# A change to a kernel

A Trainium2 kernel in raw Bass for eight cores. Each change is traced through the code before it is run; then its result is given, and at the end why.

## The inputs

From the reference program:

~~~python
D_MODEL = 1024
BATCH = 8
SEQ = 4096
DEPTH = 1
MLSTM_HEADS = 4
MLSTM_DIM = D_MODEL
MLSTM_HEAD_DIM = MLSTM_DIM // MLSTM_HEADS
MLSTM_CHUNK = 64
CONV_WIDTH = 3
SGU_DIM = D_MODEL
SGU_GROUPS = 8
SGU_GROUP_DIM = SGU_DIM // SGU_GROUPS
SGU_CHUNK = 128
FF_DIM = 4 * D_MODEL
N_BRANCH = 2
N_GATE_ROWS = 4
F_BIAS_LO = 3.0
F_BIAS_HI = 6.0
EPS = 1e-6
IN_SIZES = (2 * MLSTM_DIM, MLSTM_DIM, MLSTM_DIM, SGU_DIM, SGU_DIM, N_BRANCH * D_MODEL, N_GATE_ROWS * MLSTM_HEADS)
D_IN = 2 * MLSTM_DIM + MLSTM_DIM + MLSTM_DIM + SGU_DIM + SGU_DIM + N_BRANCH * D_MODEL + N_GATE_ROWS * MLSTM_HEADS
kernel_name = 'hybrid_mlstm_sgu_block'
def setup_inputs(seed: int = 0) -> dict:
    key = jax.random.key(seed)
    ks = jax.random.split(key, 20)
    D = D_MODEL
    H = MLSTM_HEADS
    nrm = jax.random.normal
    f32 = jnp.float32
    x = nrm(ks[0], (BATCH, SEQ, D), f32)
    c = nrm(ks[1], (BATCH, D), f32)
    w_ada = nrm(ks[2], (DEPTH, D, 6 * D), f32) * (0.5 * D ** -0.5)
    b_ada = 0.01 * nrm(ks[3], (DEPTH, 6 * D), f32)
    norm1_g = 1.0 + 0.01 * nrm(ks[4], (DEPTH, D), f32)
    norm2_g = 1.0 + 0.01 * nrm(ks[5], (DEPTH, D), f32)
    w_in = nrm(ks[6], (DEPTH, D, D_IN), f32) * D ** -0.5
    f_lin = jnp.linspace(F_BIAS_LO, F_BIAS_HI, H, dtype=f32)
    zeros_h = jnp.zeros((H,), f32)
    b_if = jnp.stack([zeros_h, f_lin, zeros_h, f_lin])[None] + 0.1 * nrm(ks[7], (DEPTH, N_GATE_ROWS, H), f32)
    conv_w = nrm(ks[8], (DEPTH, CONV_WIDTH, 2 * MLSTM_DIM), f32) * CONV_WIDTH ** -0.5
    conv_b = 0.01 * nrm(ks[9], (DEPTH, 2 * MLSTM_DIM), f32)
    mh_g = 1.0 + 0.01 * nrm(ks[10], (DEPTH, MLSTM_DIM), f32)
    ln_v_g = 1.0 + 0.01 * nrm(ks[11], (DEPTH, SGU_DIM), f32)
    ln_v_b = 0.01 * nrm(ks[12], (DEPTH, SGU_DIM), f32)
    w_s = nrm(ks[13], (DEPTH, SGU_GROUPS, SGU_CHUNK, SGU_CHUNK), f32) * SGU_CHUNK ** -0.5
    b_s = 1.0 + 0.1 * nrm(ks[14], (DEPTH, SGU_GROUPS, SGU_CHUNK), f32)
    w_out = nrm(ks[15], (DEPTH, D, D), f32) * D ** -0.5
    w1 = nrm(ks[16], (DEPTH, D, FF_DIM), f32) * D ** -0.5
    w2 = nrm(ks[17], (DEPTH, FF_DIM, D), f32) * FF_DIM ** -0.5
    normf_g = 1.0 + 0.01 * nrm(ks[18], (D,), f32)
    return {'x': x, 'c': c, 'w_ada': w_ada, 'b_ada': b_ada, 'norm1_g': norm1_g, 'norm2_g': norm2_g,
            'w_in': w_in, 'b_if': b_if, 'conv_w': conv_w, 'conv_b': conv_b, 'mh_g': mh_g,
            'ln_v_g': ln_v_g, 'ln_v_b': ln_v_b, 'w_s': w_s, 'b_s': b_s, 'w_out': w_out,
            'w1': w1, 'w2': w2, 'normf_g': normf_g}
~~~

## The kernel

This version passes the check below. Parts that the changes do not touch are left out, as marked.

~~~python
import numpy as np
import ml_dtypes
from contextlib import ExitStack
import concourse.bass as bass
import concourse.mybir as mybir
from concourse.bass_utils import run_bass_kernel_spmd
F32 = mybir.dt.float32
BF16 = mybir.dt.bfloat16
ALU = mybir.AluOpType
AF = mybir.ActivationFunctionType
D = 1024
S = 4096
NT = 32
DIN = 8208
EPS = 1e-6
ARENA_WORDS = 52992
ENGS = ["pe", "act", "dve", "pool", "sp"]
class Res:
    __slots__ = ("name", "lw", "rd")
    def __init__(self, name):
        self.name = name
        self.lw = None
        self.rd = []
class DSem:
    __slots__ = ("handle", "n", "last")
    def __init__(self, handle):
        self.handle = handle
        self.n = 0
        self.last = None
class Op:
    __slots__ = ("eng", "fn", "deps", "gid", "seg", "signal", "dsem", "dval", "count", "occ", "lat",
                 "pos", "fin", "nrem", "succ", "rdy", "waits", "is_bar", "line", "soft", "_excl", "rank")
SYNC_LAT = 0.35
class Sched:
    def __init__(self):
        self.all = []
        self.res = {}
        self.seg = 0
        self.by_rank = set()
        self.lead = 0
    def R(self, *key):
        r = self.res.get(key)
        if r is None:
            r = Res(key)
            self.res[key] = r
        return r
    def op(self, eng, fn, reads=(), writes=(), dsem=None, occ=0.3, lat=None):
        o = Op()
        o.eng = eng
        o.fn = fn
        o.gid = len(self.all)
        o.rank = o.gid - self.lead
        o.seg = self.seg
        o.signal = False
        o.dsem = dsem
        o.dval = 0
        o.count = 0
        o.occ = occ
        o.lat = occ if lat is None else lat
        o.is_bar = False
        import sys as _sys
        f_ = _sys._getframe(1)
        while f_.f_code.co_name != "build_program" and f_.f_back is not None and f_.f_code.co_name not in ("chunk_pair", "prep_part", "p2_proj", "ffn1"):
            f_ = f_.f_back
        o.line = f_.f_lineno
        deps = {}
        soft = set()
        hard = set()
        def add(d, is_soft=False):
            if d is not None and d.seg == o.seg:
                deps[d.gid] = d
                (soft if is_soft else hard).add(d.gid)
        excl = [r for r in reads if r.name[0] == "bank" and r not in writes]
        if excl:
            reads = [r for r in reads if r.name[0] != "bank"]
        for r in reads:
            add(r.lw)
        for w in writes:
            add(w.lw)
            for rr in w.rd:
                add(rr)
        for w in excl:
            lw = w.lw
            if lw is not None:
                add(lw, is_soft=(lw.eng == eng and w in getattr(lw, "_excl", ())))
            for rr in w.rd:
                add(rr)
        o._excl = excl
        writes = list(writes) + excl
        if dsem is not None:
            add(dsem.last, is_soft=True)
            dsem.n += 1
            o.dval = 16 * dsem.n
            dsem.last = o
        o.soft = soft - hard
        o.deps = list(deps.values())
        for r in reads:
            if r.rd and r.rd[-1].seg != o.seg:
                r.rd = []
            r.rd.append(o)
        for w in writes:
            w.lw = o
            w.rd = []
        self.all.append(o)
        return o
    def barrier(self):
        self.seg += 1
    def schedule(self):
        import heapq
        nseg = self.seg + 1
        segs = [[] for _ in range(nseg)]
        for o in self.all:
            segs[o.seg].append(o)
        order = {e: [] for e in ENGS}
        for si, ops in enumerate(segs):
            for o in ops:
                o.succ = []
                o.nrem = len(o.deps)
                o.rdy = 0.0
            for o in ops:
                for d in o.deps:
                    d.succ.append(o)
            urgent = si in self.by_rank
            ready = {e: [] for e in ENGS}
# ... lines 125 to 179 left out
        for e in ENGS:
            seen = {}
            for o in order[e]:
# ... lines 183 to 197 left out
                for key, (val, d) in need.items():
                    seen[key] = val
                    if d.dsem is None:
                        d.signal = True
                    o.waits.append(d)
        for e in ENGS:
            c = 0
# ... lines 205 to 209 left out
def build_program(debug=False, stop_after=99):
    nc = bass.Bass("TRN2", target_bir_lowering=False)
    SCH = Sched()
    R = SCH.R
    def din(name, shape, dt=F32):
        return nc.dram_tensor(name, list(shape), dt, kind="ExternalInput").ap()
    x = din("x", [S, D])
    c_b = din("c_b", [128, 8])
    w_ada = din("w_ada", [D, 6 * D])
    b_ada = din("b_ada", [1, 6 * D])
    n1gb = din("n1gb", [128, D])
    n2gp = din("n2gp", [128, 8])
    w_in = din("w_in", [D, DIN])
    bifb = din("bifb", [128, 512])
    cwp = din("cwp", [128, 48])
    cbp = din("cbp", [128, 16])
    mhgb = din("mhgb", [128, D])
    lngb = din("lngb", [128, D])
    lnbb = din("lnbb", [128, D])
    wsT = din("wsT", [128, 1024])
    bsp = din("bsp", [128, 8])
# ... lines 231 to 234 left out
    cmask = din("cmask", [128, 640])
    identb = din("identb", [128, 128], BF16)
    out = nc.dram_tensor("out", [S, D], F32, kind="ExternalOutput").ap()
    sk = "ExternalOutput" if debug else "Internal"
    mod_d = nc.dram_tensor("mod_d", [6 * D], F32, kind=sk).ap()
    mix_d = nc.dram_tensor("mix_d", [S, D], BF16, kind=sk).ap()
    hf_d = [nc.dram_tensor(f"hf{j}_d", [S, 256], F32, kind=sk).ap() for j in range(2)]
    wq_d = [nc.dram_tensor(f"wq{j}_d", [128, 8, 768], BF16, kind=sk).ap() for j in range(4)]
    wg_d = [nc.dram_tensor(f"wg{j}_d", [128, 8, 512], BF16, kind=sk).ap() for j in range(4)]
    mixa_d = nc.dram_tensor("mixa_d", [S, D], BF16, kind=sk).ap()
    x1_d = nc.dram_tensor("x1_d", [S, D], F32, kind=sk).ap()
    es = ExitStack()
    with es:
        arena = es.enter_context(nc.sbuf_tensor("arena", [128, ARENA_WORDS], F32))
        ps_all = es.enter_context(nc.psum_tensor("ps", [128, 4096], F32))[:, :]
        banks = [ps_all[:, i * 512:(i + 1) * 512] for i in range(8)]
        esem = {e: es.enter_context(nc.semaphore(f"sem_{e}")) for e in ENGS}
        nsem = [0]
        def new_dsem():
            nsem[0] += 1
            return DSem(es.enter_context(nc.semaphore(f"dsem{nsem[0]}")))
        ptr = [0]
        def alloc(shape, dt=F32):
            n = 1
            for s_ in shape[1:]:
                n *= s_
            nb = n * (4 if dt == F32 else 2)
            nb = (nb + 31) // 32 * 32
            off = ptr[0]
            ptr[0] += nb
            assert (ptr[0] <= top[0] or off >= top[0]) and ptr[0] <= ARENA_WORDS * 4, ("arena overflow", ptr[0], top[0])
            ap = arena[:, off // 4:(off + nb) // 4]
            if dt != F32:
                ap = ap.bitcast(dt)
            ap = ap[:, 0:n]
            if len(shape) == 3:
                ap = ap.rearrange("p (a b) -> p a b", a=shape[1], b=shape[2])
            return ap
        top = [ARENA_WORDS * 4]
        def alloc_top(shape, dt=F32):
            n = 1
            for s_ in shape[1:]:
                n *= s_
            nb = (n * (4 if dt == F32 else 2) + 31) // 32 * 32
            top[0] -= nb
            save = ptr[0]
            ptr[0] = top[0]
            ap = alloc(shape, dt)
            ptr[0] = save
            return ap
        def bank_bf(i):
            return banks[i][:, :].bitcast(BF16)
        def PB(i):
            return R("bank", i)
        def nfree(ap):
            n = 1
            for s_ in ap.shape[1:]:
                n *= s_
            return n
        def E(eng, fn, reads=(), writes=(), occ=0.3):
            return SCH.op(eng, fn, reads, writes, occ=occ)
        def DMA(q, o_ap, i_ap, reads, writes, sem, **kw):
            if q == "pool":
                sem = new_dsem()
            nbytes = nfree(o_ap) * o_ap.shape[0] * (4 if o_ap.dtype == F32 else 2)
            return SCH.op(q, lambda e, o_ap=o_ap, i_ap=i_ap, kw=kw: e.dma_start(out=o_ap, in_=i_ap, **kw),
                          reads, writes, dsem=sem, occ=0.4 if q == "sp" else 1.5, lat=3.0 + nbytes / (200e3 if q == 'sp' else 120e3))
        def MMG(items, reads, writes):
            def fn(e, items=items):
                ins = None
                for (o_, l_, r_, st, sp) in items:
                    ins = e.matmul(o_, l_, r_, start=st, stop=sp)
                return ins
            t = 0.0
            for (o_, l_, r_, st, sp) in items:
                t += max(64, nfree(r_)) * 0.000417 * (4 if l_.dtype == F32 else 1) + 0.0025
            return SCH.op("pe", fn, reads, writes, occ=t, lat=t + 0.15)
        def TRG(items, reads, writes):
            def fn(e, items=items):
                ins = None
                for (o_, i_) in items:
                    ins = e.transpose(o_, i_, ident)
                return ins
            t = 0.065 * len(items)
            return SCH.op("pe", fn, reads, writes, occ=t, lat=t + 0.15)
        def ACTF(o_, i_, func, reads, writes, eng="act", **kw):
            t = 0.17 + nfree(o_) * 0.000833 + (0.19 if "accum_out" in kw else 0.0)
            t += 0.093 * sum(not isinstance(kw.get(n_, 1.0), float) for n_ in ("scale", "bias"))
            return SCH.op("act", lambda e, o_=o_, i_=i_, func=func, kw=kw: e.activation(o_, i_, func, **kw),
                          reads, writes, occ=t)
        def vcost(eng, o_):
            if eng == "dve":
                return 0.16 if nfree(o_) < 16 else 0.18 + nfree(o_) * 0.00104
            return 0.15 + nfree(o_) * 0.0022
        def TS(eng, o_, i_, s1, s2, op0, op1, reads, writes):
            t = vcost(eng, o_) if eng == "dve" else 0.2 + nfree(o_) * 0.0012
            if op1 is None:
                return E(eng, lambda e, o_=o_, i_=i_: e.tensor_scalar(o_, i_, s1, None, op0), reads, writes, t)
            return E(eng, lambda e, o_=o_, i_=i_: e.tensor_scalar(o_, i_, s1, s2, op0, op1), reads, writes, t)
        def TT(eng, o_, a_, b_, op, reads, writes):
            return E(eng, lambda e, o_=o_, a_=a_, b_=b_, op=op: e.tensor_tensor(o_, a_, b_, op), reads, writes,
                     0.6 if op == ALU.pow else vcost(eng, o_))
        def STT(o_, a_, sc, b_, op0, op1, reads, writes):
            return E("dve", lambda e, o_=o_, a_=a_, sc=sc, b_=b_, op0=op0, op1=op1:
                     e.scalar_tensor_tensor(o_, a_, sc, b_, op0, op1), reads, writes, vcost("dve", o_))
        def RSTD(ve_ap, out_ap, r_in, r_out):
            return TT("pool", out_ap, ve_ap, neghalf[:, 0:1], ALU.pow, [r_in, RC], [r_out])
        csem = new_dsem()
        RC = R("consts")
        ident = alloc([128, 128], BF16)
        cm = alloc([128, 640])
        maskF = cm[:, 0:128]
        maskB = cm[:, 128:256]
        ones = cm[:, 256:384]
        maskFq = cm[:, 384:512]
        maskBq = cm[:, 512:640]
        neghalf = alloc([128, 8])
        cB = alloc([128, 8])
        bifs = alloc([128, 512])
        cws = alloc([128, 48])
        cbs = alloc([128, 16])
        bss = alloc([128, 8])
        n2gs = alloc([128, 8])
        for (dst, src) in [(ident, identb), (cm, cmask), (cB, c_b), (bifs, bifb), (cws, cwp), (cbs, cbp),
                           (bss, bsp), (n2gs, n2gp)]:
            DMA("sp", dst, src, [], [RC], csem)
        E("pool", lambda e: e.memset(neghalf, -0.5), [], [RC])
        hT = alloc([128, 8, S], BF16)
        base_persist = ptr[0]
        def RH(i):
            return R("hT", i)
        cact = alloc([128, 8])
        csig = alloc([128, 8])
        bada_s = alloc([1, 6 * D])
        NW0 = 4
        rowb = [alloc([1, 512]) for _ in range(NW0)]
        wst = [alloc([128, 8, 512]) for _ in range(NW0)]
        wst_sem = [new_dsem() for _ in range(NW0)]
        row_sem = [new_dsem() for _ in range(NW0)]
        DMA("sp", bada_s[0:1, :], b_ada[0:1, :], [], [RC], csem)
        ACTF(cact, cB, AF.Silu, [RC], [R("cact")])
        RMOD = R("mod_d")
        for nb in range(12):
            b = nb % NW0
            DMA("sp", wst[b], w_ada[:, nb * 512:(nb + 1) * 512].rearrange("(kc p) n -> p kc n", p=128),
                [], [R("wst", b)], wst_sem[b])
            MMG([(banks[b][0:1, 0:512], cact[:, kc:kc + 1], wst[b][:, kc, :], kc == 0, kc == 7) for kc in range(8)],
                [R("cact"), R("wst", b)], [PB(b)])
            TT("dve", rowb[b][0:1, :], banks[b][0:1, 0:512], bada_s[0:1, nb * 512:(nb + 1) * 512], ALU.add,
               [PB(b), RC], [R("rowb", b)])
            DMA("sp", mod_d[nb * 512:(nb + 1) * 512].rearrange("(o n) -> o n", o=1), rowb[b][0:1, :],
                [R("rowb", b)], [RMOD], row_sem[b])
        SCH.barrier()
        ptr[0] = base_persist
        wsgu = alloc([128, 8, 3072], BF16)
        wsgu_sem = new_dsem()
        RW = R("lnc")
        RWs = [R("wsgu", 0), R("wsgu", 1)]
        wss = alloc([128, 8, 128], BF16)
        def p2_weight_loads(after):
            DMA("pool", wsgu[:, :, 0:2048], w_in[:, 4096:6144].rearrange("(kc p) n -> p kc n", p=128), after, [RWs[0]], None)
            DMA("pool", wsgu[:, :, 2048:3072], w_in[:, 7168:8192].rearrange("(kc p) n -> p kc n", p=128), after, [RWs[1]], None)
            DMA("pool", wss, wsT.rearrange("p (g q) -> p g q", g=8), after, [R("wss")], None)
        lgs = alloc([128, D])
        lbs = alloc([128, D])
        DMA("sp", lgs, lngb, [], [RW], wsgu_sem)
        DMA("sp", lbs, lnbb, [], [RW], wsgu_sem)
        base_p2w = ptr[0]
        A1b = alloc([128, D])
        B1b = alloc([128, D])
        tln = alloc([128, D])
        n1s = tln
        p1sem = new_dsem()
        DMA("sp", n1s, n1gb, [], [R("p1c")], p1sem)
        DMA("sp", A1b, mod_d[1024:2048].partition_broadcast(128), [RMOD], [R("p1c")], p1sem)
        DMA("sp", B1b, mod_d[0:1024].partition_broadcast(128), [RMOD], [R("p1c")], p1sem)
        STT(A1b, A1b, 1.0, n1s, ALU.add, ALU.mult, [R("p1c")], [R("A1b")])
        NXB = 2
        xb = [alloc([128, D]) for _ in range(NXB)]
        xsem = [new_dsem() for _ in range(NXB)]
        junk = alloc([128, D], BF16)
        ss = alloc([128, 64])
        t1 = [alloc([128, D])]
        xh = [alloc([128, D], BF16)] * 2
        def phase1_tile(i):
            k3, k2 = i % NXB, i % 2
            DMA("sp", xb[k3], x[i * 128:(i + 1) * 128, :], [], [R("xb", k3)], xsem[k3])
            ACTF(junk, xb[k3], AF.Square, [R("xb", k3)], [R("junk"), R("ss", i)], accum_out=ss[:, i:i + 1])
            TS("dve", ss[:, 32 + i:33 + i], ss[:, i:i + 1], 1.0 / D, EPS, ALU.mult, ALU.add, [R("ss", i)], [R("ve", i)])
            RSTD(ss[:, 32 + i:33 + i], ss[:, i:i + 1], R("ve", i), R("rs", i))
            STT(t1[0], xb[k3], ss[:, i:i + 1], A1b, ALU.mult, ALU.mult, [R("xb", k3), R("rs", i), R("A1b")], [R("t1", 0)])
            TT("dve", xh[k2], t1[0], B1b, ALU.add, [R("t1", 0), R("p1c")], [R("xh", 0)])
            TRG([(bank_bf(7)[:, kc * 128:(kc + 1) * 128], xh[k2][:, kc * 128:(kc + 1) * 128]) for kc in range(8)],
                [R("xh", 0), RC], [PB(7)])
            ACTF(hT[:, :, i * 128:(i + 1) * 128], bank_bf(7).rearrange("p (a b) -> p a b", a=8, b=128), AF.Copy,
                 [PB(7)], [RH(i)])
        wg = alloc_top([128, 8, 16], BF16)
        DMA("pool", wg, w_in[:, 8192:8208].rearrange("(kc p) n -> p kc n", p=128), [], [R("wg")], None)
        precast = []
        for h in range(4):
            for j, c0 in enumerate((0, 1024, 2048)):
                precast.append((wq_d[h][:, :, j * 256:(j + 1) * 256], c0 + h * 256, R("wq_d", h, j)))
        for h in range(4):
            for j, c0 in enumerate((3072, 6144)):
                precast.append((wg_d[h][:, :, j * 256:(j + 1) * 256], c0 + h * 256, R("wg_d", h, j)))
        def cast_weights(i):
            if 8 <= i < 8 + len(precast):
                dst, c0, rr = precast[i - 8]
                DMA("pool", dst, w_in[:, c0:c0 + 256].rearrange("(kc p) n -> p kc n", p=128), [R("ss", i)], [rr], None)
        sg = [alloc([128, D])]
        gu = [alloc([128, D]) for _ in range(2)]
        gv = [alloc([128, D]) for _ in range(2)]
        vn = [alloc([128, D], BF16)] * 2
        yb = alloc([128, D])
        mxb = [alloc([128, D], BF16)] * 2
        mxb_sem = [new_dsem()] * 2
        st2 = alloc([128, 32 * 16])
        def RM(i):
            return R("mix_d", i)
        def p2_proj(i):
            for g in range(6):
                MMG([(banks[g][:, 0:512], hT[:, kc, i * 128:(i + 1) * 128], wsgu[:, kc, g * 512:(g + 1) * 512],
                      kc == 0, kc == 7) for kc in range(8)], [RH(i)] + RWs, [PB(g)])
        phase1_tile(0)
        phase1_tile(1)
        p2_weight_loads([R("ss", 1)])
        p2_proj(0)
        for i in range(NT):
            k = i % 2
            sb = i * 16
            if i + 2 < NT:
                phase1_tile(i + 2)
                cast_weights(i + 2)
            def act_u():
                for hh in range(2):
                    cs = slice(hh * 512, (hh + 1) * 512)
                    ACTF(gu[k][:, cs], banks[hh][:, :], AF.Gelu, [PB(hh)], [R("gu", k, hh)])
            def act_v():
                for hh in range(2):
                    cs = slice(hh * 512, (hh + 1) * 512)
                    ACTF(gv[k][:, cs], banks[2 + hh][:, :], AF.Gelu, [PB(2 + hh)], [R("gv", k, hh)])
                    E("dve", lambda e, o_=st2[:, sb + hh * 6:sb + hh * 6 + 6], i_=gv[k][:, cs]: e.bn_stats(o_, i_),
                      [R("gv", k, hh)], [R("st2", i, hh)])
            def act_m():
                for hh in range(2):
                    cs = slice(hh * 512, (hh + 1) * 512)
                    ACTF(sg[0][:, cs], banks[4 + hh][:, :], AF.Sigmoid, [PB(4 + hh)], [R("sg", 0, hh)])
            if i % 2 == 0:
                act_u(); act_v(); act_m()
            else:
                act_m(); act_v(); act_u()
            if i + 1 < NT:
                p2_proj(i + 1)
            E("dve", lambda e, o_=st2[:, sb + 12:sb + 14], i_=st2[:, sb:sb + 12]: e.bn_aggr(o_, i_),
              [R("st2", i, 0), R("st2", i, 1)], [R("mv", i)])
            TS("dve", st2[:, sb + 14:sb + 15], st2[:, sb + 13:sb + 14], EPS, None, ALU.add, None,
               [R("mv", i)], [R("ve2", i)])
            RSTD(st2[:, sb + 14:sb + 15], st2[:, sb + 15:sb + 16], R("ve2", i), R("rs2", i))
            STT(tln, gv[k], st2[:, sb + 12:sb + 13], lgs, ALU.subtract, ALU.mult,
                [R("gv", k, 0), R("gv", k, 1), R("mv", i), RW], [R("tln")])
            STT(vn[k], tln, st2[:, sb + 15:sb + 16], lbs, ALU.mult, ALU.add, [R("tln"), R("rs2", i), RW], [R("vn", 0)])
            for rnd in range(2):
                bk = 6
                MMG([(banks[bk][:, (g8 % 4) * 128:(g8 % 4 + 1) * 128], wss[:, g8, :], vn[k][:, g8 * 128:(g8 + 1) * 128],
                      True, True) for g8 in range(4 * rnd, 4 * rnd + 4)], [R("vn", 0), R("wss")], [PB(bk)])
                for g8 in range(4 * rnd, 4 * rnd + 4):
                    gs = slice(g8 * 128, (g8 + 1) * 128)
                    STT(yb[:, gs], banks[bk][:, (g8 % 4) * 128:(g8 % 4 + 1) * 128], bss[:, g8:g8 + 1], gu[k][:, gs],
                        ALU.add, ALU.mult, [PB(bk), RC, R("gu", k, g8 // 4)], [R("yb", g8)])
            TT("pool", mxb[k], yb, sg[0], ALU.mult,
               [R("yb", g8) for g8 in range(8)] + [R("sg", 0, 0), R("sg", 0, 1)], [R("mxb", 0)])
            DMA("sp", mix_d[i * 128:(i + 1) * 128, :], mxb[k], [R("mxb", 0)], [RM(i)], mxb_sem[k])
        SCH.barrier()
        ptr[0] = base_persist
        if stop_after <= 2:
            return finish(nc, SCH, esem, None)
        gsc = {nm: alloc([128, 128]) for nm in ["uF", "sF", "uB", "sB"]}
        wvi = alloc([128, 256])
        base_heads = ptr[0]
        G = alloc([128, 32, 16])
        SPf = alloc([128, 128])
        SPb = alloc([128, 128])
        tmpe = alloc([128, 128])
        RG = R("gates")
        for i in range(NT):
            MMG([(banks[0][:, i * 16:(i + 1) * 16], hT[:, kc, i * 128:(i + 1) * 128], wg[:, kc, :], kc == 0, kc == 7)
                 for kc in range(8)], [RH(i), R("wg")], [PB(0)])
        TT("dve", G.rearrange("p a b -> p (a b)"), banks[0][:, :], bifs, ALU.add, [PB(0), RC], [RG])
        for (SPx, c0, key) in [(SPf, 4, "SPf"), (SPb, 12, "SPb")]:
            ACTF(tmpe.rearrange("p (a b) -> p a b", a=32, b=4), G[:, :, c0:c0 + 4], AF.Exp, [RG], [R("tmpe")], scale=-1.0)
            ACTF(SPx, tmpe, AF.Ln, [R("tmpe")], [R(key)], bias=1.0)
        MMG([(banks[1][:, 0:128], maskF, SPf, True, True)], [R("SPf"), RC], [PB(1)])
        MMG([(banks[1][:, 128:256], maskB, SPb, True, True)], [R("SPb"), RC], [PB(1)])
        MMG([(banks[1][:, 256:384], ones, SPf, True, True)], [R("SPf"), RC], [PB(1)])
        MMG([(banks[1][:, 384:512], ones, SPb, True, True)], [R("SPb"), RC], [PB(1)])
        RGS = R("gsc")
        ACTF(gsc["sF"], banks[1][:, 256:384], AF.Exp, [PB(1)], [RGS], scale=-1.0)
        ACTF(gsc["sB"], banks[1][:, 384:512], AF.Exp, [PB(1)], [RGS], scale=-1.0)
        TT("dve", tmpe.rearrange("p (a b) -> p a b", a=32, b=4), banks[1][:, 0:128].rearrange("p (a b) -> p a b", a=32, b=4),
           G[:, :, 0:4], ALU.add, [PB(1), RG, R("SPf"), R("SPb")], [R("tmpe")])
        ACTF(gsc["uF"], tmpe, AF.Exp, [R("tmpe")], [RGS])
        TT("dve", tmpe.rearrange("p (a b) -> p a b", a=32, b=4), banks[1][:, 128:256].rearrange("p (a b) -> p a b", a=32, b=4),
           G[:, :, 8:12], ALU.add, [PB(1), RG, RGS], [R("tmpe")])
        ACTF(gsc["uB"], tmpe, AF.Exp, [R("tmpe")], [RGS])
        for ci, nm in enumerate(["F", "B"]):
# ... lines 540 to 546 left out
        ptr[0] = base_heads
        NS = 10
# ... lines 549 to 573 left out
        NSM = 8
        sml = alloc([128, NSM * 8])
        E("pool", lambda e: e.memset(halo, 0.0), [], [R("halo", c_) for c_ in range(4)])
        def RHF(hh_, i):
            return R("hf_d", hh_ % 2, i)
        def load_qkv(h):
            DMA("sp", wqkv, wq_d[h], [R("wq_d", h, j) for j in range(3)], [R("wqkv")], wqkv_sem)
        def load_og(h):
            DMA("sp", wog, wg_d[h], [R("wg_d", h, j) for j in range(2)], [R("wog")], wog_sem)
            DMA("sp", mhs[h % 2], mhgb[:, h * 256:(h + 1) * 256], [], [R("mhs", h % 2)], mhs_sem[h % 2])
        free_slots = list(range(NS))
        slot_of = {}
        BQ = [0, 1]
        BV, BOG, BN, BD = 2, 3, {"F": 4, "B": 5}, 6
        qctr = [0]
        def conv_w(h, ct):
            return (0 if ct < 2 else 8) + h * 2 + (ct % 2)
# ... lines 591 to 602 left out
        def prep_qk(h, b, ct):
# ... lines 604 to 609 left out
            RA = R("acc", a)
# ... lines 611 to 619 left out
            else:
                ACTF(kTb[b % 2][:, ct - 2, :], ac, AF.Silu, [RA, RC], [R("kT", b % 2, ct - 2)], bias=cbs[:, cti:cti + 1])
        def prep_v(h, b, pr):
            sl = slot_of[(h, b)]
            for j in range(2):
# ... lines 625 to 636 left out
        def prep_s(h, b):
# ... lines 638 to 652 left out
            ACTF(ktS[sl].rearrange("p a b -> p (a b)"), bank_bf(BV), AF.Copy, [PB(BV)], [R("kt", sl)])
        def prep_part(h, b, m):
            if m == 0:
                if b == 0:
# ... lines 657 to 708 left out
        def chunk_pair(hF, iF, hB, iB):
# ... lines 710 to 713 left out
            RSM = R("sml", t % NSM)
            if hF is not None:
                recur("F", hF, iF)
            if hB is not None:
                bsl = slice(iB * 128, (iB + 1) * 128)
                k3 = t % 3
                DMA("sp", hfi[k3], hf_d[hB % 2][bsl, :], [RHF(hB, iB)], [R("hfi", k3)], hfi_sem[k3])
# ... lines 721 to 723 left out
                RT = R("tg", k2)
# ... lines 725 to 749 left out
                DMA("sp", hf_d[hF % 2][fsl, :], hfo[k2], [R("hfo", k2)], [RHF(hF, iF)], hfo_sem[k2])
# ... lines 751 to 759 left out
                DMA("sp", mixa_d[bsl, hB * 256:(hB + 1) * 256], mxo[k2], [R("mxo", k2)], [R("mixa_d", iB, hB)], mxo_sem[k2])
# ... lines 761 to 777 left out
        ptr[0] = 0
        if stop_after <= 3:
            return finish(nc, SCH, esem, None)
        ptr[0] = base_persist - 8 * S * 2
        top[0] = ARENA_WORDS * 4
# ... lines 783 to 787 left out
        RWO = R("wo")
        RWF = R("wf")
# ... lines 790 to 803 left out
        DMA("sp", g1s, mod_d[2048:3072].partition_broadcast(128), [RMOD], [RWO], wosem)
        DMA("sp", g2s, mod_d[5120:6144].partition_broadcast(128), [RMOD], [RWF], wfsem)
        DMA("sp", nfs, nfgb, [], [RWF], wfsem)
        DMA("sp", A2p, mod_d[4096:5120].rearrange("(c p) -> p c", p=128), [RMOD], [RWF], wfsem,
            allow_slow_non_contiguous=True)
        DMA("sp", B2p, mod_d[3072:4096].rearrange("(c p) -> p c", p=128), [RMOD], [RWF], wfsem,
            allow_slow_non_contiguous=True)
# ... lines 811 to 822 left out
        def RX1(i):
            return R("x1_d", i)
# ... lines 825 to 828 left out
            DMA("sp", mxi[k3], mix_d[ts_, :], [RM(i)], [R("mxi", k3)], mxi_sem[k3])
            DMA("sp", xi[k3], x[ts_, :], [], [R("xi", k3)], xi_sem[k3])
            DMA("sp", mai[k3], mixa_d[ts_, :], [R("mixa_d", i, hh_) for hh_ in range(4)], [R("mai", k3)], mai_sem[k3])
# ... lines 832 to 842 left out
            DMA("sp", x1_d[ts_, :], x1o[k], [R("x1o", k)], [RX1(i)], x1o_sem[k])
        SCH.barrier()
        ptr[0] = base_p4
# ... lines 846 to 858 left out
        NG = S // 256
        for g in range(NG):
# ... lines 861 to 865 left out
                DMA("sp", xg[kg][:, s_, :], x1_d[ts_, :], [RX1(i)], [R("xg", kg, s_)], xg_sem[kg][s_])
# ... lines 867 to 877 left out
            rh2 = [R("h2T", kg, 0), R("h2T", kg, 1)]
            def ffn1(ft):
                bk = ft % 3
                MMG([(banks[bk][:, 0:256], w1s[:, kc, ft * 128:(ft + 1) * 128], h2T[kg][:, kc, :], kc == 0, kc == 7)
                     for kc in range(8)], rh2 + RW1, [PB(bk)])
# ... lines 883 to 911 left out
                out_ops.append(DMA("sp", out[ts_, :], tf[s_], [R("tf", s_, 0), R("tf", s_, 1)], [R("out", i)], ob_sem[s_]))
        return finish(nc, SCH, esem, out_ops)
def finish(nc, SCH, esem, out_ops):
    order = SCH.schedule()
    def replay(e, h):
        for o in order[e]:
            for d in o.waits:
                if d.dsem is not None:
                    h.wait_ge(d.dsem.handle, d.dval)
                else:
                    h.wait_ge(esem[d.eng], d.count)
            if o.fn is None:
                if o.signal:
                    h.nop().then_inc(esem[e], 1)
                continue
            ins = o.fn(h)
            if o.dsem is not None:
                ins.then_inc(o.dsem.handle, 16)
            elif o.signal:
                ins.then_inc(esem[e], 1)
    with nc.Block() as block:
        @block.tensor
        def _(h):
            replay("pe", h)
        @block.scalar
        def _(h):
            replay("act", h)
        @block.vector
        def _(h):
            replay("dve", h)
        @block.gpsimd
        def _(h):
            replay("pool", h)
        @block.sync
        def _(h):
            replay("sp", h)
    return nc
def host_inputs(b, x, c, w_ada, b_ada, norm1_g, norm2_g, w_in, b_if, conv_w, conv_b, mh_g,
                ln_v_g, ln_v_b, w_s, b_s, w_out, w1, w2, normf_g):
    f = np.float32
    def bc(v):
        return np.ascontiguousarray(np.broadcast_to(np.asarray(v, f).reshape(1, -1), (128, v.size)))
# ... lines 954 to 956 left out
    cm = np.concatenate([mF, mB, np.ones((128, 128), f), mF / 16.0, mB / 16.0], axis=1)
    cw = np.asarray(conv_w[0], f)
    cwp = np.ascontiguousarray(cw.reshape(3, 16, 128).transpose(2, 1, 0).reshape(128, 48))
    cbp = np.ascontiguousarray(np.asarray(conv_b[0], f).reshape(16, 128).T)
# ... lines 961 to 983 left out
def kernel(**inputs):
    inputs = {k: np.asarray(v) for k, v in inputs.items()}
    nc = build_program()
    in_maps = [host_inputs(b, **inputs) for b in range(8)]
    res = run_bass_kernel_spmd(nc, in_maps, core_ids=list(range(8)))
    return np.stack([np.asarray(r["out"], dtype=np.float32) for r in res.results], axis=0)
~~~

## The check

Each version is built for the chip and then run in the instruction-level simulator with its race detector on. The run must end, and the outputs must be finite and agree with the reference within bounds. A version can fail by a data race, a semaphore race, a deadlock, NaN or inf, wrong values, a read of memory that it has not written, or a refusal by the build. The simulator fills memory that was never written with NaN and refuses most reads of bytes that still belong to an earlier tile.

## Change 1, to the kernel above

~~~diff
--- before.py
+++ after.py
@@ -38,6 +38,7 @@
         self.seg = 0
         self.by_rank = set()
         self.lead = 0
+        self.consts = []
     def R(self, *key):
         r = self.res.get(key)
         if r is None:
@@ -60,7 +61,7 @@
         o.is_bar = False
         import sys as _sys
         f_ = _sys._getframe(1)
-        while f_.f_code.co_name != "build_program" and f_.f_back is not None and f_.f_code.co_name not in ("chunk_pair", "prep_part", "p2_proj", "ffn1"):
+        while f_.f_code.co_name != "build_program" and f_.f_back is not None and f_.f_code.co_name not in ("chunk_pair", "prep_part", "p2_proj", "p2_gates", "norm1_a", "norm1_b", "norm1_t", "mod_part", "mod_load", "ffn1"):
             f_ = f_.f_back
         o.line = f_.f_lineno
         deps = {}
@@ -73,6 +74,8 @@
         excl = [r for r in reads if r.name[0] == "bank" and r not in writes]
         if excl:
             reads = [r for r in reads if r.name[0] != "bank"]
+        if any(r.name[0] == "consts" for r in reads):
+            reads = list(reads) + self.consts
         for r in reads:
             add(r.lw)
         for w in writes:
@@ -103,6 +106,16 @@
             w.rd = []
         self.all.append(o)
         return o
+    def alias(self, old, new):
+        prev = []
+        for key in old:
+            r = self.R(*key)
+            prev += ([r.lw] if r.lw is not None else []) + r.rd
+        prev = list({o.gid: o for o in prev}.values())
+        for key in new:
+            r = self.R(*key)
+            assert r.lw is None and not r.rd, key
+            r.rd = list(prev)
     def barrier(self):
         self.seg += 1
     def schedule(self):
@@ -299,7 +312,7 @@
             nbytes = nfree(o_ap) * o_ap.shape[0] * (4 if o_ap.dtype == F32 else 2)
             return SCH.op(q, lambda e, o_ap=o_ap, i_ap=i_ap, kw=kw: e.dma_start(out=o_ap, in_=i_ap, **kw),
                           reads, writes, dsem=sem, occ=0.4 if q == "sp" else 1.5, lat=3.0 + nbytes / (200e3 if q == 'sp' else 120e3))
-        def MMG(items, reads, writes):
+        def MMG(items, reads, writes, share=1):
             def fn(e, items=items):
                 ins = None
                 for (o_, l_, r_, st, sp) in items:
@@ -308,6 +321,7 @@
             t = 0.0
             for (o_, l_, r_, st, sp) in items:
                 t += max(64, nfree(r_)) * 0.000417 * (4 if l_.dtype == F32 else 1) + 0.0025
+            t /= share
             return SCH.op("pe", fn, reads, writes, occ=t, lat=t + 0.15)
         def TRG(items, reads, writes):
             def fn(e, items=items):
@@ -339,7 +353,6 @@
                      e.scalar_tensor_tensor(o_, a_, sc, b_, op0, op1), reads, writes, vcost("dve", o_))
         def RSTD(ve_ap, out_ap, r_in, r_out):
             return TT("pool", out_ap, ve_ap, neghalf[:, 0:1], ALU.pow, [r_in, RC], [r_out])
-        csem = new_dsem()
         RC = R("consts")
         ident = alloc([128, 128], BF16)
         cm = alloc([128, 640])
@@ -355,81 +368,120 @@
         cbs = alloc([128, 16])
         bss = alloc([128, 8])
         n2gs = alloc([128, 8])
-        for (dst, src) in [(ident, identb), (cm, cmask), (cB, c_b), (bifs, bifb), (cws, cwp), (cbs, cbp),
-                           (bss, bsp), (n2gs, n2gp)]:
-            DMA("sp", dst, src, [], [RC], csem)
+        for n, (dst, src) in enumerate([(ident, identb), (cm, cmask), (cB, c_b), (bifs, bifb), (cws, cwp), (cbs, cbp),
+                           (bss, bsp), (n2gs, n2gp)]):
+            SCH.consts.append(R("const", n))
+            DMA("sp", dst, src, [], [R("const", n)], new_dsem())
         E("pool", lambda e: e.memset(neghalf, -0.5), [], [RC])
         hT = alloc([128, 8, S], BF16)
         base_persist = ptr[0]
         def RH(i):
             return R("hT", i)
-        cact = alloc([128, 8])
-        csig = alloc([128, 8])
-        bada_s = alloc([1, 6 * D])
-        NW0 = 4
-        rowb = [alloc([1, 512]) for _ in range(NW0)]
-        wst = [alloc([128, 8, 512]) for _ in range(NW0)]
-        wst_sem = [new_dsem() for _ in range(NW0)]
-        row_sem = [new_dsem() for _ in range(NW0)]
-        DMA("sp", bada_s[0:1, :], b_ada[0:1, :], [], [RC], csem)
-        ACTF(cact, cB, AF.Silu, [RC], [R("cact")])
+        SCH.by_rank.add(SCH.seg)
         RMOD = R("mod_d")
-        for nb in range(12):
-            b = nb % NW0
-            DMA("sp", wst[b], w_ada[:, nb * 512:(nb + 1) * 512].rearrange("(kc p) n -> p kc n", p=128),
-                [], [R("wst", b)], wst_sem[b])
-            MMG([(banks[b][0:1, 0:512], cact[:, kc:kc + 1], wst[b][:, kc, :], kc == 0, kc == 7) for kc in range(8)],
-                [R("cact"), R("wst", b)], [PB(b)])
-            TT("dve", rowb[b][0:1, :], banks[b][0:1, 0:512], bada_s[0:1, nb * 512:(nb + 1) * 512], ALU.add,
-               [PB(b), RC], [R("rowb", b)])
-            DMA("sp", mod_d[nb * 512:(nb + 1) * 512].rearrange("(o n) -> o n", o=1), rowb[b][0:1, :],
-                [R("rowb", b)], [RMOD], row_sem[b])
-        SCH.barrier()
-        ptr[0] = base_persist
-        wsgu = alloc([128, 8, 3072], BF16)
-        wsgu_sem = new_dsem()
-        RW = R("lnc")
-        RWs = [R("wsgu", 0), R("wsgu", 1)]
+        G = alloc_top([128, 32, 16])
+        wsgu = [alloc([128, 8, 512], BF16) for _ in range(6)]
         wss = alloc([128, 8, 128], BF16)
-        def p2_weight_loads(after):
-            DMA("pool", wsgu[:, :, 0:2048], w_in[:, 4096:6144].rearrange("(kc p) n -> p kc n", p=128), after, [RWs[0]], None)
-            DMA("pool", wsgu[:, :, 2048:3072], w_in[:, 7168:8192].rearrange("(kc p) n -> p kc n", p=128), after, [RWs[1]], None)
-            DMA("pool", wss, wsT.rearrange("p (g q) -> p g q", g=8), after, [R("wss")], None)
         lgs = alloc([128, D])
         lbs = alloc([128, D])
-        DMA("sp", lgs, lngb, [], [RW], wsgu_sem)
-        DMA("sp", lbs, lnbb, [], [RW], wsgu_sem)
-        base_p2w = ptr[0]
         A1b = alloc([128, D])
         B1b = alloc([128, D])
-        tln = alloc([128, D])
-        n1s = tln
-        p1sem = new_dsem()
-        DMA("sp", n1s, n1gb, [], [R("p1c")], p1sem)
-        DMA("sp", A1b, mod_d[1024:2048].partition_broadcast(128), [RMOD], [R("p1c")], p1sem)
-        DMA("sp", B1b, mod_d[0:1024].partition_broadcast(128), [RMOD], [R("p1c")], p1sem)
-        STT(A1b, A1b, 1.0, n1s, ALU.add, ALU.mult, [R("p1c")], [R("A1b")])
-        NXB = 2
+        NXB = 3
         xb = [alloc([128, D]) for _ in range(NXB)]
         xsem = [new_dsem() for _ in range(NXB)]
-        junk = alloc([128, D], BF16)
+        xh = [alloc([128, D], BF16) for _ in range(2)]
         ss = alloc([128, 64])
-        t1 = [alloc([128, D])]
-        xh = [alloc([128, D], BF16)] * 2
-        def phase1_tile(i):
-            k3, k2 = i % NXB, i % 2
-            DMA("sp", xb[k3], x[i * 128:(i + 1) * 128, :], [], [R("xb", k3)], xsem[k3])
-            ACTF(junk, xb[k3], AF.Square, [R("xb", k3)], [R("junk"), R("ss", i)], accum_out=ss[:, i:i + 1])
+        st2 = alloc([128, 4 * 16])
+        wg = alloc([128, 8, 16], BF16)
+        cact = alloc([128, 8])
+        bh = alloc([128, 8])
+        bada = alloc([128, 512])
+        row = alloc([128, 512])
+        wst = alloc([128, 8, 512])
+        base_mod = ptr[0]
+        bsem = new_dsem()
+        msem = new_dsem()
+        wasem = [new_dsem() for _ in range(8)]
+        wst2 = wst.rearrange("p a b -> p (a b)")
+        wad = [wsgu[4 + j].bitcast(F32).rearrange("p a b -> p (a b)") for j in range(2)]
+        wad += [wst2[:, 0:2048], wst2[:, 2048:4096]] + [alloc([128, 2048]) for _ in range(4)]
+        n1s = lgs
+        for j in range(4):
+            DMA("sp", bada[32 * j:32 * j + 1, :], b_ada[0:1, j * 512:(j + 1) * 512], [], [R("bada")], new_dsem())
+        ACTF(cact, cB, AF.Silu, [RC], [R("cact")])
+        def load_x(i):
+            DMA("sp", xb[i % NXB], x[i * 128:(i + 1) * 128, :], [], [R("xb", i % NXB)], xsem[i % NXB])
+        for kc in range(8):
+            DMA("sp", wad[kc], w_ada[kc * 128:(kc + 1) * 128, 0:2048], [], [R("wad", kc)], wasem[kc])
+            if kc == 1:
+                load_x(0)
+                DMA("sp", n1s, n1gb, [], [R("lgs")], msem)
+        load_x(1)
+        def p2_weight_loads():
+            for n, g in enumerate((2, 3, 0, 1, 4, 5)):
+                c0 = 4096 + g * 512 if g < 4 else 7168 + (g - 4) * 512
+                DMA("pool", wsgu[g], w_in[:, c0:c0 + 512].rearrange("(kc p) n -> p kc n", p=128),
+                    [R("wad", 4)] if n == 0 else [], [R("wsgu", g)], None)
+                if n == 2:
+                    DMA("pool", wss, wsT.rearrange("p (g q) -> p g q", g=8), [], [R("wss")], None)
+                    DMA("pool", wg, w_in[:, 8192:8208].rearrange("(kc p) n -> p kc n", p=128), [], [R("wg")], None)
+        for kc in range(8):
+            MMG([(banks[0][32 * j:32 * j + 1, 0:512], cact[:, kc:kc + 1], wad[kc][:, j * 512:(j + 1) * 512], kc == 0, kc == 7)
+                 for j in range(4)], [R("cact"), R("wad", kc)], [PB(0)], share=3)
+            if kc == 4:
+                for j in range(2):
+                    SCH.alias([("wad", j)], [("wsgu", 4 + j)])
+                p2_weight_loads()
+        lnsem = new_dsem()
+        for j in range(4):
+            pr = slice(32 * j, 32 * j + 1)
+            TT("dve", row[pr, :], banks[0][pr, :], bada[pr, :], ALU.add, [PB(0), R("bada")], [R("row", j)])
+            MMG([(banks[1 + j][:, 0:512], ones[pr, 0:128], row[pr, :], True, True)], [R("row", j), RC], [PB(1 + j)])
+        for j in range(2):
+            cs = slice(j * 512, (j + 1) * 512)
+            ACTF(B1b[:, cs], banks[1 + j][:, :], AF.Copy, [PB(1 + j)], [R("B1b")])
+            STT(A1b[:, cs], banks[3 + j][:, :], 1.0, n1s[:, cs], ALU.add, ALU.mult, [PB(3 + j), R("lgs")], [R("A1b")])
+        DMA("sp", lgs, lngb, [R("B1b"), R("A1b")], [R("lgs")], lnsem)
+        DMA("sp", lbs, lnbb, [], [R("lbs")], new_dsem())
+        def norm1_a(i):
+            k3 = i % NXB
+            ACTF(xh[i % 2], xb[k3], AF.Square, [R("xb", k3)], [R("xh", i % 2), R("ss", i)], accum_out=ss[:, i:i + 1])
             TS("dve", ss[:, 32 + i:33 + i], ss[:, i:i + 1], 1.0 / D, EPS, ALU.mult, ALU.add, [R("ss", i)], [R("ve", i)])
             RSTD(ss[:, 32 + i:33 + i], ss[:, i:i + 1], R("ve", i), R("rs", i))
-            STT(t1[0], xb[k3], ss[:, i:i + 1], A1b, ALU.mult, ALU.mult, [R("xb", k3), R("rs", i), R("A1b")], [R("t1", 0)])
-            TT("dve", xh[k2], t1[0], B1b, ALU.add, [R("t1", 0), R("p1c")], [R("xh", 0)])
+        def norm1_b(i):
+            k3, k2 = i % NXB, i % 2
+            e = "dve" if i == 0 else "pool"
+            ACTF(xb[k3], xb[k3], AF.Copy, [R("xb", k3), R("rs", i)], [R("xb", k3)], scale=ss[:, i:i + 1])
+            TT(e, xb[k3], xb[k3], A1b, ALU.mult, [R("xb", k3), R("A1b")], [R("xb", k3)])
+            TT(e, xh[k2], xb[k3], B1b, ALU.add, [R("xb", k3), R("B1b")], [R("xh", k2)])
+        def norm1_t(i):
+            k2 = i % 2
             TRG([(bank_bf(7)[:, kc * 128:(kc + 1) * 128], xh[k2][:, kc * 128:(kc + 1) * 128]) for kc in range(8)],
-                [R("xh", 0), RC], [PB(7)])
+                [R("xh", k2), RC], [PB(7)])
             ACTF(hT[:, :, i * 128:(i + 1) * 128], bank_bf(7).rearrange("p (a b) -> p a b", a=8, b=128), AF.Copy,
                  [PB(7)], [RH(i)])
-        wg = alloc_top([128, 8, 16], BF16)
-        DMA("pool", wg, w_in[:, 8192:8208].rearrange("(kc p) n -> p kc n", p=128), [], [R("wg")], None)
+        norm1_a(0)
+        load_x(2)
+        norm1_a(1)
+        norm1_b(0)
+        norm1_t(0)
+        norm1_b(1)
+        norm1_t(1)
+        norm1_a(2)
+        load_x(3)
+        SCH.alias([("wad", kc) for kc in range(2, 8)],
+                  [("sg", k, hh) for k in range(2) for hh in range(2)] + [("gu", k, hh) for k in range(2) for hh in range(2)]
+                  + [("gv", k, hh) for k in range(2) for hh in range(2)] + [("vn", k) for k in range(2)]
+                  + [("mxb",), ("wst",)])
+        ptr[0] = base_mod
+        gu = [alloc([128, D]) for _ in range(2)]
+        gv = [alloc([128, D]) for _ in range(2)]
+        sg = [alloc([128, D]) for _ in range(2)]
+        vn = [alloc([128, D], BF16) for _ in range(2)]
+        mxb = [alloc([128, D], BF16)] * 2
+        mxb_sem = [new_dsem()] * 2
+        TS("dve", wss, wss, 0.5, None, ALU.mult, None, [R("wss")], [R("wss")])
+        TS("dve", bh, bss, 0.5, None, ALU.mult, None, [RC], [R("bh")])
         precast = []
         for h in range(4):
             for j, c0 in enumerate((0, 1024, 2048)):
@@ -441,85 +493,97 @@
             if 8 <= i < 8 + len(precast):
                 dst, c0, rr = precast[i - 8]
                 DMA("pool", dst, w_in[:, c0:c0 + 256].rearrange("(kc p) n -> p kc n", p=128), [R("ss", i)], [rr], None)
-        sg = [alloc([128, D])]
-        gu = [alloc([128, D]) for _ in range(2)]
-        gv = [alloc([128, D]) for _ in range(2)]
-        vn = [alloc([128, D], BF16)] * 2
-        yb = alloc([128, D])
-        mxb = [alloc([128, D], BF16)] * 2
-        mxb_sem = [new_dsem()] * 2
-        st2 = alloc([128, 32 * 16])
+        wst_sem = new_dsem()
+        b2sem = new_dsem()
+        rowsem = new_dsem()
+        def mod_load(n):
+            c0 = 2048 + n * 512
+            DMA("sp", wst, w_ada[:, c0:c0 + 512].rearrange("(kc p) n -> p kc n", p=128), [R("ss", 3 + 3 * n)], [R("wst")], wst_sem)
+            for j in range(4):
+                DMA("sp", bada[32 * j:32 * j + 1, 0:128], b_ada[0:1, c0 + j * 128:c0 + (j + 1) * 128], [], [R("bada")], b2sem)
+        def mod_part(n):
+            c0 = 2048 + n * 512
+            MMG([(banks[6][32 * j:32 * j + 1, 0:128], cact[:, kc:kc + 1], wst[:, kc, j * 128:(j + 1) * 128], kc == 0, kc == 7)
+                 for kc in range(8) for j in range(4)], [R("cact"), R("wst")], [PB(6)], share=3)
+            for j in range(4):
+                pr = slice(32 * j, 32 * j + 1)
+                TT("dve", row[pr, 0:128], banks[6][pr, 0:128], bada[pr, 0:128], ALU.add,
+                   [PB(6), R("bada")], [R("row", j)])
+                DMA("sp", mod_d[c0 + j * 128:c0 + (j + 1) * 128].rearrange("(o n) -> o n", o=1), row[pr, 0:128],
+                    [R("row", j)], [RMOD], rowsem)
         def RM(i):
             return R("mix_d", i)
+        RG = R("gates")
         def p2_proj(i):
-            for g in range(6):
-                MMG([(banks[g][:, 0:512], hT[:, kc, i * 128:(i + 1) * 128], wsgu[:, kc, g * 512:(g + 1) * 512],
-                      kc == 0, kc == 7) for kc in range(8)], [RH(i)] + RWs, [PB(g)])
-        phase1_tile(0)
-        phase1_tile(1)
-        p2_weight_loads([R("ss", 1)])
+            for g in (2, 3, 0, 1, 4, 5):
+                MMG([(banks[g][:, 0:512], hT[:, kc, i * 128:(i + 1) * 128], wsgu[g][:, kc, :],
+                      kc == 0, kc == 7) for kc in range(8)], [RH(i), R("wsgu", g)], [PB(g)])
+        def p2_gates(i):
+            MMG([(banks[6][:, 0:16], hT[:, kc, i * 128:(i + 1) * 128], wg[:, kc, :], kc == 0, kc == 7)
+                 for kc in range(8)], [RH(i), R("wg")], [PB(6)])
+            TT("dve", G[:, i, :], banks[6][:, 0:16], bifs[:, i * 16:(i + 1) * 16], ALU.add, [PB(6), RC], [RG])
         p2_proj(0)
         for i in range(NT):
             k = i % 2
-            sb = i * 16
+            sb = (i % 4) * 16
             if i + 2 < NT:
-                phase1_tile(i + 2)
-                cast_weights(i + 2)
-            def act_u():
-                for hh in range(2):
-                    cs = slice(hh * 512, (hh + 1) * 512)
-                    ACTF(gu[k][:, cs], banks[hh][:, :], AF.Gelu, [PB(hh)], [R("gu", k, hh)])
-            def act_v():
-                for hh in range(2):
-                    cs = slice(hh * 512, (hh + 1) * 512)
-                    ACTF(gv[k][:, cs], banks[2 + hh][:, :], AF.Gelu, [PB(2 + hh)], [R("gv", k, hh)])
-                    E("dve", lambda e, o_=st2[:, sb + hh * 6:sb + hh * 6 + 6], i_=gv[k][:, cs]: e.bn_stats(o_, i_),
-                      [R("gv", k, hh)], [R("st2", i, hh)])
-            def act_m():
-                for hh in range(2):
-                    cs = slice(hh * 512, (hh + 1) * 512)
-                    ACTF(sg[0][:, cs], banks[4 + hh][:, :], AF.Sigmoid, [PB(4 + hh)], [R("sg", 0, hh)])
-            if i % 2 == 0:
-                act_u(); act_v(); act_m()
-            else:
-                act_m(); act_v(); act_u()
+                norm1_b(i + 2)
+            if i + 3 < NT:
+                norm1_a(i + 3)
+                cast_weights(i + 3)
+            if i + 4 < NT:
+                load_x(i + 4)
+            for hh in range(2):
+                cs = slice(hh * 512, (hh + 1) * 512)
+                ACTF(gv[k][:, cs], banks[2 + hh][:, :], AF.Gelu, [PB(2 + hh)], [R("gv", k, hh)])
+                E("dve", lambda e, o_=st2[:, sb + hh * 6:sb + hh * 6 + 6], i_=gv[k][:, cs]: e.bn_stats(o_, i_),
+                  [R("gv", k, hh)], [R("st2", i % 4, hh)], 0.7)
+            for hh in range(2):
+                cs = slice(hh * 512, (hh + 1) * 512)
+                ACTF(gu[k][:, cs], banks[hh][:, :], AF.Gelu, [PB(hh)], [R("gu", k, hh)])
+            for hh in range(2):
+                cs = slice(hh * 512, (hh + 1) * 512)
+                ACTF(sg[k][:, cs], banks[4 + hh][:, :], AF.Tanh, [PB(4 + hh)], [R("sg", k, hh)], scale=0.5)
+            p2_gates(i)
             if i + 1 < NT:
                 p2_proj(i + 1)
+            if i % 3 == 1 and i < 24:
+                mod_load(i // 3)
+            if i % 3 == 0 and 3 <= i < 27:
+                mod_part(i // 3 - 1)
             E("dve", lambda e, o_=st2[:, sb + 12:sb + 14], i_=st2[:, sb:sb + 12]: e.bn_aggr(o_, i_),
-              [R("st2", i, 0), R("st2", i, 1)], [R("mv", i)])
+              [R("st2", i % 4, 0), R("st2", i % 4, 1)], [R("mv", i % 4)])
             TS("dve", st2[:, sb + 14:sb + 15], st2[:, sb + 13:sb + 14], EPS, None, ALU.add, None,
-               [R("mv", i)], [R("ve2", i)])
-            RSTD(st2[:, sb + 14:sb + 15], st2[:, sb + 15:sb + 16], R("ve2", i), R("rs2", i))
-            STT(tln, gv[k], st2[:, sb + 12:sb + 13], lgs, ALU.subtract, ALU.mult,
-                [R("gv", k, 0), R("gv", k, 1), R("mv", i), RW], [R("tln")])
-            STT(vn[k], tln, st2[:, sb + 15:sb + 16], lbs, ALU.mult, ALU.add, [R("tln"), R("rs2", i), RW], [R("vn", 0)])
+               [R("mv", i % 4)], [R("ve2", i % 4)])
+            RSTD(st2[:, sb + 14:sb + 15], st2[:, sb + 15:sb + 16], R("ve2", i % 4), R("rs2", i % 4))
+            rgv = [R("gv", k, 0), R("gv", k, 1)]
+            STT(gv[k], gv[k], st2[:, sb + 12:sb + 13], lgs, ALU.subtract, ALU.mult, rgv + [R("mv", i % 4), R("lgs")], rgv)
+            STT(vn[k], gv[k], st2[:, sb + 15:sb + 16], lbs, ALU.mult, ALU.add, rgv + [R("rs2", i % 4), R("lbs")], [R("vn", k)])
+            if i + 2 < NT:
+                norm1_t(i + 2)
             for rnd in range(2):
-                bk = 6
-                MMG([(banks[bk][:, (g8 % 4) * 128:(g8 % 4 + 1) * 128], wss[:, g8, :], vn[k][:, g8 * 128:(g8 + 1) * 128],
-                      True, True) for g8 in range(4 * rnd, 4 * rnd + 4)], [R("vn", 0), R("wss")], [PB(bk)])
+                MMG([(banks[6][:, (g8 % 4) * 128:(g8 % 4 + 1) * 128], wss[:, g8, :], vn[k][:, g8 * 128:(g8 + 1) * 128],
+                      True, True) for g8 in range(4 * rnd, 4 * rnd + 4)], [R("vn", k), R("wss")], [PB(6)])
                 for g8 in range(4 * rnd, 4 * rnd + 4):
                     gs = slice(g8 * 128, (g8 + 1) * 128)
-                    STT(yb[:, gs], banks[bk][:, (g8 % 4) * 128:(g8 % 4 + 1) * 128], bss[:, g8:g8 + 1], gu[k][:, gs],
-                        ALU.add, ALU.mult, [PB(bk), RC, R("gu", k, g8 // 4)], [R("yb", g8)])
-            TT("pool", mxb[k], yb, sg[0], ALU.mult,
-               [R("yb", g8) for g8 in range(8)] + [R("sg", 0, 0), R("sg", 0, 1)], [R("mxb", 0)])
-            DMA("sp", mix_d[i * 128:(i + 1) * 128, :], mxb[k], [R("mxb", 0)], [RM(i)], mxb_sem[k])
+                    STT(gu[k][:, gs], banks[6][:, (g8 % 4) * 128:(g8 % 4 + 1) * 128], bh[:, g8:g8 + 1], gu[k][:, gs],
+                        ALU.add, ALU.mult, [PB(6), R("bh"), R("gu", k, g8 // 4)], [R("gu", k, g8 // 4)])
+            ryb = [R("gu", k, 0), R("gu", k, 1)]
+            rsg = [R("sg", k, 0), R("sg", k, 1)]
+            STT(mxb[k], sg[k], 1.0, gu[k], ALU.add, ALU.mult, ryb + rsg, [R("mxb")])
+            DMA("sp", mix_d[i * 128:(i + 1) * 128, :], mxb[k], [R("mxb")], [RM(i)], mxb_sem[k])
         SCH.barrier()
         ptr[0] = base_persist
+        top[0] = ARENA_WORDS * 4
         if stop_after <= 2:
             return finish(nc, SCH, esem, None)
         gsc = {nm: alloc([128, 128]) for nm in ["uF", "sF", "uB", "sB"]}
         wvi = alloc([128, 256])
         base_heads = ptr[0]
-        G = alloc([128, 32, 16])
         SPf = alloc([128, 128])
         SPb = alloc([128, 128])
         tmpe = alloc([128, 128])
-        RG = R("gates")
-        for i in range(NT):
-            MMG([(banks[0][:, i * 16:(i + 1) * 16], hT[:, kc, i * 128:(i + 1) * 128], wg[:, kc, :], kc == 0, kc == 7)
-                 for kc in range(8)], [RH(i), R("wg")], [PB(0)])
-        TT("dve", G.rearrange("p a b -> p (a b)"), banks[0][:, :], bifs, ALU.add, [PB(0), RC], [RG])
+        SCH.by_rank.add(SCH.seg)
         for (SPx, c0, key) in [(SPf, 4, "SPf"), (SPb, 12, "SPb")]:
             ACTF(tmpe.rearrange("p (a b) -> p a b", a=32, b=4), G[:, :, c0:c0 + 4], AF.Exp, [RG], [R("tmpe")], scale=-1.0)
             ACTF(SPx, tmpe, AF.Ln, [R("tmpe")], [R(key)], bias=1.0)
~~~

### Trace

1. Hunks in order.
   - `Sched`: `self.consts`; an op reading a resource named "consts" also reads every entry. `alias(old, new)` copies old accessors into the `rd` of new keys.
   - `MMG` gains `share`, which alters only the cost.
   - `csem` goes; nine const loads get nine semaphores.
   - The modulation phase and its barrier go. Rows 0:2048 of `w_ada` are processed in banks 0 to 4 into `A1b`/`B1b`; the rest is spread over the tile loop through bank 6, `wst`, `bada`, `row`.
   - `wsgu` becomes six tiles, and `wad` overlays `wsgu[4]`, `wsgu[5]`, `wst` and space after `base_mod`.
   - norm1 splits into a/b/t with 3 `xb` and 2 `xh`. `Sigmoid` becomes `Tanh` with halved `wss` and `bh`. `st2` shrinks to 4 slots.
   - Gates move into the loop (`G` at the arena top, bank 6). `top[0]` is reset after the barrier.

2. Constants. Is a reader of `ident` or `ones` still ordered after its load? `reads = list(reads) + self.consts` adds all nine `R("const", n)`, and `add(r.lw)` takes each DMA. All nine are registered before `ACTF(cact, cB, ...)`, the first reader. The `neghalf` memset still writes RC. Each DMA has its own semaphore, so no count is shared.

3. Space. Constants: 256+2560+32+32+2048+192+64+32+32 = 5248. `hT` 65536 gives 70784. `wsgu` 49152 gives 119936; `wss` 121984; `lgs`, `lbs` 130176; `A1b`, `B1b` 138368; `xb` 150656; `xh` 154752; `ss` 155008; `st2` 155264; `wg` 155520; `cact`, `bh` 155584; `bada`, `row` 159680; `wst` 176064 = `base_mod`. Four `wad` of 8192 end at 208832. The arena is 211968 and `G` takes 2048, so top is 209920. It fits with 1088 bytes. The second layout from `base_mod` is 8192+8192+8192+4096+2048 = 30720, inside the 32768 of `wad[4..7]`.

4. Overlays. Can `wsgu[4]` be loaded over `wad[0]` while it is being read? At kc == 4 the MMGs 0 to 4 are recorded, and `alias([("wad", j)], [("wsgu", 4 + j)])` puts the DMA and its MMG into `rd`. The weight DMA's `for rr in w.rd` then waits for both. The second alias covers wad 2 to 7 for `sg`, `gu`, `gv`, `vn`, `mxb`, `wst`, all recorded later. The assertion `r.lw is None and not r.rd` holds: none of these keys was used before. `wad[2]`, `wad[3]` lie in `wst`, whose key is in the list.

5. First modulation matmuls. `banks[0][32 * j:32 * j + 1, 0:512]`, `kc == 0` starts four groups in one bank. Does one start clear another's bits? The Trainium skill's PSUM page says a zero region is the bank times the quadrants written and that groups in different quadrants are independent; outputs are at partitions 0, 32, 64, 96, one quadrant each. The kc ops each write PB(0), so they are chained through `w.lw`. `start` is only at kc 0, `stop` at kc 7. `mod_part` has the same form in bank 6, 0:128, with kc outside j.

6. Broadcast matmuls. `ones[pr, 0:128]` and `row[pr, :]` both start at partition 32j, K = 1, output on `banks[1 + j]`. The TensorE page allows tile starts 0/32/64/96, so 96 is legal by it. Values: row j holds columns 512j to 512j+511. B1b takes banks 1, 2 = mod[0:1024]; A1b takes banks 3, 4 = mod[1024:2048], plus one, times `n1s`. That matches the removed loads.

7. `n1s = lgs`. Is lngb written over it too soon? `DMA("sp", lgs, lngb, [R("B1b"), R("A1b")], [R("lgs")], ...)` waits for both STT readers in `rd`. The halves of `B1b` are written by two chained ops with the same key, so the last writer implies both.

8. norm1 rotation. Prologue: a0 (xh0), load 2, a1 (xh1), b0, t0, b1, t1, a2 (xh0 after t0), load 3 into slot 0 after b0. Trip i = 0: b2 on xb2/xh0, a3 scratch on xh1 after t1, load 4 into slot 1 after b1, t2. Middle trip i = 10: b12 on xb0/xh0, a13 on xb1/xh1 (t11 was recorded in trip 9), load 14 into xb2, whose tile 11 ended with b11 in trip 9. Last: b and t for 31 at i = 29, a31 at i = 28, load 31 at i = 27. `p2_proj(i + 1)` needs t(i+1), recorded in trip i-1. Every access is under `R("xb", k3)` or `R("xh", k2)`.

9. `ss[:, i]` is rewritten by RSTD under "rs". Could the TS read the new value? RSTD reads "ve", written by that TS, so the write follows the read. The later scale operand reads `R("rs", i)`.

10. Operands. `TT("pool", ...)` touches only SBUF in both cases. The Copy activation takes a [128,1] scale, which the ScalarE page describes as a pointer operand. All PSUM outputs are fp32 or the existing bf16 transpose. DVE ops on `row[pr]`, `bada[pr]` share a quadrant. Pool-to-Pool read after write passes through hard deps; how `schedule` emits same-engine waits is in left-out lines, so it cannot be checked.

11. `mod_load`/`mod_part`. Loads at i = 1, 4, ..., 22 give n = 0..7; parts at i = 3, ..., 24 give n = 0..7. c0 runs 2048 to 5632, ending at 6144. `wst` and `bada` loads of n+1 come after part n, and wait for its readers. The four `bada` DMAs share `b2sem`, but each writes `R("bada")`, so each waits for the full count of the previous one. The `rowsem` stores are chained by RMOD likewise. `mod_d[0:2048]` is unwritten; the printed readers start at 2048, so nothing printed reads it.

12. Gate in SGU. sigmoid(m) = 0.5(1+tanh(m/2)). With `wss` and `bh` halved, (bank6 + bh)·gu·(tanh+1) equals the old product; halving bf16 is exact. The in-place `wss` scaling follows its DMA and precedes all uses by `R("wss")`. `gu` in place is under its own key; the final STT reads both halves. `R("sg", k, hh)` separates the slots. `st2` slots i % 4 carry st2, mv, ve2, rs2 keys, so trip i+4 waits for trip i's readers.

13. Gates. `G[:, i, :]` gets bank 6 columns 0:16 plus `bifs[:, i*16:...]`, the same layout as the old flat add. Bank 6 is serial under PB(6) with the SGU rounds and `mod_part`. `G` at 209920 lies above all phase buffers. After the barrier, could head buffers cover it? The old G, SPf and tmpe sat at `base_heads` and were overlaid by the same later allocations; the separating lines 540 to 546 are left out, so the ordering is not visible, but SPf and tmpe need it still.

14. Semaphores: phases up to 2 go from about 38 to 60, an increase of 22; the rest is partly left out, with few visible arrays, so a shortage is unlikely.

15. Deadlock. Every dep, alias included, points to an earlier gid, so the graph has no cycle; the ranking code is left out.

16. No fault was found. The riskiest accesses are the `wad` overlays, closed by `r.rd = list(prev)`, and the four accumulation groups in one bank, closed by the quadrant rule. Remaining doubt is with a builder rule on partition 96 and with the unseen lines. Forecast: it passes.

Verdict before the run: it passes the check (chance of passing: 77 in 100).

### Result

The version passed the check. It also gave the right result on a Trainium2 chip.

## Why change 1 passed

A near version failed with a data race:

~~~text
RaceCondition: Single-core race (core 0)
READ(arena) without proper synchronization with prior op WRITE(arena) which is DVE instruction #4, but this READ is only synchronized with DVE instructions through #0.
Prior Instruction I-22016 : DVE TensorScalarPtr out=[dt.float32@arena_set+51688:[[52992, 128], [1, 8]]] in=[dt.float32@arena_set+1296:[[52992, 128], [1, 8]], 0.5] op0=AluOpType.mult reverse0=False op1=AluOpType.bypass reverse1=False apply_transpose=False is_tensor_scalar_addr=False is_scalar_tensor_tensor=False is_tensor_tensor_scan=False negate_second_output=False 
[cut]
~~~

From that version to this one (the hunks that bear on the fault; 17 others are left out):

~~~diff
--- before.py
+++ after.py
@@ -391,4 +395,5 @@
         wg = alloc([128, 8, 16], BF16)
         cact = alloc([128, 8])
+        bh = alloc([128, 8])
         bada = alloc([128, 512])
         row = alloc([128, 512])
@@ -473,5 +481,4 @@
         mxb = [alloc([128, D], BF16)] * 2
         mxb_sem = [new_dsem()] * 2
-        bh = alloc([128, 8])
         TS("dve", wss, wss, 0.5, None, ALU.mult, None, [R("wss")], [R("wss")])
         TS("dve", bh, bss, 0.5, None, ALU.mult, None, [RC], [R("bh")])
~~~

`bh` is written by `TS("dve", bh, bss, 0.5, ...)`, whose only ordering comes from `[RC]`, so it may run before the modulation matmuls. It is safe because `bh = alloc([128, 8])` stands before `base_mod = ptr[0]`, at bytes 155552 to 155584, where no `wad` tile lies.

In the near version `bh` was allocated after `mxb`, past `ptr[0] = base_mod`. There `base_mod` is 176032, and 30720 bytes of `gu`, `gv`, `sg`, `vn` and `mxb` follow, giving 206752 bytes. That is word 51688, the message's output offset; its input word 1296 is `bss` (byte 5184). `wad[7]` covered 200608 to 208800 there, and ("bh",) was not in the `SCH.alias` list. DVE instruction #4 therefore wrote into `wad[7]`. The racing read is likely the kc == 7 matmul, ordered with DVE only through #0; the message is cut before naming it.

The deciding rule is from the code: `schedule` gets dependencies from resource names, not addresses, so bytes reused under new names with no barrier between need an alias or another dependency on the old names, or a place of their own. The other second-layout tiles keep both `ptr[0] = base_mod` and their aliases.

The trace in hindsight. The deciding steps are 3, which places `bh` below `base_mod`, and 4, which finds the rest of the second layout aliased.
Step 1, "nine const loads get nine semaphores": the list has eight. Step 1, "Rows 0:2048 of `w_ada`": they are columns; `w_ada` has 1024 rows. Step 2, "adds all nine": eight. Step 14, "from about 38 to 60, an increase of 22": 38 is right, the new count is 59, an increase of 21.
Steps 10, 13, 14 and 15 rested partly on left-out lines. The passing check and the right result on the chip settle the doubts on partition 96, on `G` and on the semaphore total for this version.

To carry over. When a change reuses a buffer's bytes for later tiles and replaces a barrier by named aliases, list every tile allocated after the pointer is moved back and check that each name is in the alias list, small constants that depend only on early loads included.
